# A change to a kernel

A Trainium2 kernel in raw Bass. Each change is traced through the code before it is run; then its result is given, and at the end why.

## The inputs

From the reference program:

~~~python
D_MODEL = 1024
BATCH = 1
SEQ = 256
DEPTH = 2
N_EVEN = (DEPTH + 1) // 2
N_ODD = DEPTH // 2
N_VRES = max(N_EVEN - 1, 0)
MIX_HALF = D_MODEL // 2
RW_WIDTH = MIX_HALF
RW_HEAD_DIM = 64
RW_HEADS = RW_WIDTH // RW_HEAD_DIM
RW_DECAY_RANK = 64
RW_ICLR_RANK = 64
RW_GATE_RANK = 128
RW_VRES_RANK = 32
RW_SHIFT_COLS = 3 * RW_WIDTH + RW_DECAY_RANK + RW_ICLR_RANK + RW_GATE_RANK
RW_SPLITS = (RW_WIDTH, 2 * RW_WIDTH, 3 * RW_WIDTH, 3 * RW_WIDTH + RW_DECAY_RANK,
             3 * RW_WIDTH + RW_DECAY_RANK + RW_ICLR_RANK)
RW_LN_EPS = 64e-5
POOL_WIDTH = MIX_HALF
POOL_WINDOWS = (2, 4, 8, 16)
POOL_GROUPS = len(POOL_WINDOWS)
POOL_GROUP_DIM = POOL_WIDTH // POOL_GROUPS
EVEN_IN = RW_SHIFT_COLS + POOL_WIDTH
EVEN_MIX = RW_WIDTH + POOL_WIDTH
DA_WIDTH = MIX_HALF
DA_HEAD_DIM = 64
DA_VALUE_DIM = 2 * DA_HEAD_DIM
DA_HEADS = DA_WIDTH // DA_VALUE_DIM
DA_QK_COLS = DA_HEADS * 2 * DA_HEAD_DIM
ROPE_THETA = 10000.0
Q_BLOCK = 128
SUBLN_EPS = 1e-5
S5_WIDTH = MIX_HALF
def setup_inputs(seed=0):
    out = dict(first_inputs(seed))
    for name, value in second_inputs(seed + 1).items():
        if name != "x":
            out[name + "_2"] = value
    return out
def setup_inputs(seed=0):
    import zlib
    import numpy as np
    out = dict(_drawn_inputs(seed))
    spreads = {}
    factors = {'rw_a0': 2.94,
     'rw_ln_g': 3.434,
     'rw_ln_b': 2.908,
     'da_q_norm': 4.146,
     'da_k_norm': 6.255,
     'da_lam_q1': 3.899,
     'da_lam_k1': 5.083,
     'da_subln': 4.423,
     's5_a_re': 64.0,
     's5_a_im': 24.928,
     's5_log_step': 23.016,
     's5_b_re': 25.064,
     's5_b_im': 30.112,
     's5_c_re': 25.528,
     's5_c_im': 28.512,
     'moe_b_group': 3.385,
     'moe_b_expert': 3.596,
     'conv_b_2': 3.132,
     'd_skip_2': 6.34,
     'ssd_norm_w_2': 4.168,
     'norm_ffn_w_2': 2.98,
     'final_norm_w_2': 8.259}
    for name, (base, spread) in spreads.items():
        noise = np.random.default_rng([zlib.crc32(name.encode()), seed]).standard_normal(out[name].shape)
        drawn = base * np.exp(spread * noise) if base else spread * noise
        out[name] = jnp.asarray(drawn.astype(out[name].dtype))
    for name, factor in factors.items():
        out[name] = (out[name] * factor).astype(out[name].dtype)
    return out
~~~

## The kernel

This version passes the check below. Parts that the changes do not touch are left out, as marked.

~~~python
import math
from contextlib import ExitStack, contextmanager
import numpy as np
import concourse.bass as bass
from concourse import mybir
from concourse.alu_op_type import AluOpType as ALU
F32 = mybir.dt.float32
F32R = mybir.dt.float32r
ACT = mybir.ActivationFunctionType
AX = mybir.AxisListType
MUL, ADD, SUB, MAX, MIN = ALU.mult, ALU.add, ALU.subtract, ALU.max, ALU.min
T = 256
NSLOT = 6
FEW = 3
SLOT = 4096
NE = 32
NA = 21640
STAGES = ["even", "moe0", "odd", "moe1", "hyb0", "ffn0", "hyb1", "ffn1", "fin"]
# ... lines 19 to 26 left out
CAP = 32
# ... lines 28 to 37 left out
    for st in stages:
# ... lines 39 to 43 left out
        if st in ("moe0", "moe1"):
# ... lines 45 to 54 left out
        if st in ("hyb0", "hyb1"):
# ... lines 56 to 65 left out
        if st in ("ffn0", "ffn1"):
# ... lines 67 to 74 left out
def tile_table(chunks):
    tiles, first = [], {}
# ... lines 77 to 79 left out
        first[name] = len(tiles)
# ... lines 81 to 94 left out
class Signal:
    def __init__(self, k, sem):
        self.k, self.sem, self.n, self.total = k, sem, 0, 0
    def up(self, *names):
        self.n += 1
        for name in names:
            self.k.at[name] = (self.sem, self.n)
        return self.sem, 1
    def now(self):
        return self.sem, self.n
class Banks:
    def __init__(self, ps, order):
        self.ps, self.order = ps, list(order)
        self.clear()
        self.of = {}
# ... lines 110 to 116 left out
        self.of[name] = b
# ... lines 118 to 137 left out
def bc(v, shape):
    return v.broadcast_to(list(shape))
def half2(p):
    return p.rearrange("p (a b) -> p a b", a=2)
class Kernel:
    def __init__(self, nc, ctx, Wd, Pd, x_in, out_d, stages):
        self.stages, self.Wd, self.Pd, self.x_in, self.out_d = stages, Wd, Pd, x_in, out_d
        def sb(name, n, t=F32):
            return ctx.enter_context(nc.sbuf_tensor(name, [128, n], t))
        def sem(name):
            return ctx.enter_context(nc.semaphore(name))
        self.X = sb("x", 2048)[:, :].rearrange("p (t d) -> p t d", t=2)
# ... lines 150 to 152 left out
        self.FLAG = ctx.enter_context(nc.sbuf_tensor("flag", [128, 2], mybir.dt.int32))
        with nc.sbuf_tensor("arena", [128, NA], F32) as arena:
# ... lines 155 to 158 left out
        with nc.sbuf_tensor("ring2", [128, (NSLOT - FEW) * SLOT + 2048], F32) as ring2:
# ... lines 160 to 167 left out
        self.banks, self.low, self.high = (Banks(self.ps, range(*r)) for r in ((0, 8), (0, 4), (4, 8)))
# ... lines 169 to 174 left out
        self.sig = {(st, e): Signal(self, sem(f"{st}_{e}")) for st in stages for e in ("pe", "dve", "act", "pool")}
# ... lines 176 to 178 left out
        for _, k, n in self.chunks:
# ... lines 180 to 186 left out
        first = split[0] if split else len(self.chunks)
        self.slot, self.freed, self.landing, self.place, held, turn = [], [], {}, {}, {}, 0
        order, aside = list(range(NSLOT)), self.aside(sem)
        for i, (name, k, n) in enumerate(self.chunks):
            if name in aside:
                area, landed, freed = aside[name]
                self.slot.append((landed, area[:, 0:k * n]))
                self.freed.append(freed)
                self.landing[name] = (landed, 16)
                continue
# ... lines 197 to 203 stand in the diff
            was, nth = held.get(s, (None, 0))
            self.freed.append(was and "free " + was)
            if name == "moe0_g0_3" or (s == 2 and was == "lora"):
                self.freed[-1] = "even mixed3"
            held[s] = (name, nth + 1)
            r, o = (ring, s) if s < FEW else (ring2, s - FEW)
            self.slot.append((self.s_slot[s], r[:, o * SLOT:o * SLOT + k * n]))
# ... lines 211 to 214 left out
        for l in range(2):
            ends = [i for i, c in enumerate(self.chunks) if c[0].startswith(f"moe{l}")]
# ... lines 217 to 221 left out
    def aside(self, sem):
        out = {}
        for st, before, done in (("moe0", "even", "even mixed3"), ("moe1", "odd", "odd z3")):
            if st in self.stages:
# ... lines 226 to 230 left out
                out[st + "_r"] = (r, sem(f"s_{st}_r"), done if st == "moe1" else None)
# ... lines 232 to 235 left out
        for banks in (self.banks, self.low, self.high):
            banks.clear()
        self.cut = {"a": 0, "v": 0}
    def keep(self, name, of):
        b = of.of[name]
        self.banks.of[name] = b
        for banks in (self.banks, self.low, self.high):
            if b in banks.order:
                banks.held[b] = name
    def after(self, name):
        if self.counting:
            return self.s_in, 1
        return self.at[name]
    def landed(self, name):
        return self.landing[name]
    def chunk(self, name):
        i = self.index[name]
        return self.slot[i][1].rearrange("p (k n) -> p k n", k=self.chunks[i][1])
    def source(self, i, n=None):
        _, k, m = self.chunks[i]
        return self.Wd[self.offs[i]:self.offs[i] + 128 * k * m].rearrange("(p n) -> p n", p=128)
    def consts(self, name):
        o, n, _ = self.coffs[name]
# ... lines 259 to 261 left out
    def par(self, name, i=0, n=1):
        at = PT[name][0]
        return self.PP[:, at + i:at + i + n]
    def stage_before(self, st):
        i = self.stages.index(st)
        return self.stages[i - 1] if i else None
    def stage_after(self, st):
        return (self.stages[self.stages.index(st) + 1:] + [None])[0]
    def ends(self, st):
        return [(s.sem, s.total) for (name, _), s in self.sig.items() if name == st and s.total]
class Area:
    def __init__(self, of, at=0, end=NA):
        self.of, self.at, self.end = of, at, end
# ... lines 275 to 285 left out
    before = K.stage_before(st)
# ... lines 287 to 295 left out
def bank(K, pe, name, of=None):
    p, was = (of or K.banks).take(name)
    if was is not None:
        pe.wait_ge(*K.after(was + " read"))
    return p
# ... lines 301 to 303 left out
C1, C2, C3 = 6.28125, 0.0019350051879882812, 3.0199159819568e-07
# ... lines 305 to 307 left out
    b, buf = Box(), Area(K.CS_T, 1408, 1946)
    (b.lr, b.st, b.rho, b.th, b.ph, b.kf, b.sn, b.cs, b.nr, b.ni, b.de, b.cr, b.ci, b.tp) = (buf(16) for _ in range(14))
    b.lm = buf(8)
    b.mx, b.sm, b.sl, b.sd = buf(16), buf(16), buf(1), buf(4)
    buf = Area(K.AR, s5_top() - 2048)
# ... lines 313 to 315 left out
def reduce2pi(v, S, dst, src, k):
    v.tensor_scalar(k, src, 1.0 / (2 * math.pi), MAGIC, MUL, ADD).then_inc(*S.up())
    v.wait_ge(*S.now())
    v.tensor_scalar(k, k, MAGIC, None, SUB).then_inc(*S.up())
    v.wait_ge(*S.now())
    less2pi(v, S, dst, src, k)
def less2pi(v, S, dst, src, k):
    v.scalar_tensor_tensor(out=dst, in0=k, scalar=-C1, in1=src, op0=MUL, op1=ADD).then_inc(*S.up())
    v.wait_ge(*S.now())
    v.scalar_tensor_tensor(out=dst, in0=k, scalar=-C2, in1=dst, op0=MUL, op1=ADD).then_inc(*S.up())
    v.wait_ge(*S.now())
    v.scalar_tensor_tensor(out=dst, in0=k, scalar=-C3, in1=dst, op0=MUL, op1=ADD).then_inc(*S.up())
    v.wait_ge(*S.now())
    v.tensor_scalar(dst, dst, 3.1415925, -3.1415925, MIN, MAX).then_inc(*S.up())
    v.wait_ge(*S.now())
def absolute(v, S, dst, src, name):
    v.scalar_tensor_tensor(out=dst, in0=src, scalar=-1.0, in1=src, op0=MUL, op1=MAX).then_inc(*S.up(name))
def sincos_act(K, a, S, sn, cs, r, mag, reduced, name):
    a.wait_ge(*K.after(reduced))
    a.activation(sn, r, ACT.Sin).then_inc(*S.up())
    a.activation(cs, mag, ACT.Sin, bias=K.par("hpi"), scale=-1.0).then_inc(*S.up(name))
def s5_pre_dve(K, v, st):
    S, b = K.sig[st, "dve"], s5_bufs(K)
    lm = b.lm
    def own():
        v.wait_ge(*S.now())
# ... lines 342 to 348 left out
    v.tensor_reduce(lm[:, 0:2], b.AG[:, 0:2, 0:64], AX.X, ADD).then_inc(*S.up("s5 lam"))
# ... lines 350 to 352 left out
    v.tensor_scalar(lm[:, 4:5], lm[:, 4:5], LAM_INIT, None, SUB).then_inc(*S.up())
    v.tensor_scalar(b.lr, K.par("s5_re", 0, 16), -1e-4, None, MIN).then_inc(*S.up())
# ... lines 355 to 369 left out
    v.tensor_scalar(b.nr, b.nr, 1.0, None, SUB).then_inc(*S.up())
# ... lines 371 to 390 left out
    for q in range(4):
# ... lines 392 to 398 left out
        v.tensor_scalar(b.KF, b.KF, MAGIC, None, SUB).then_inc(*S.up())
# ... lines 400 to 405 left out
def s5_pre_act(K, a, st):
    S, b = K.sig[st, "act"], s5_bufs(K)
# ... lines 408 to 410 left out
    a.activation(b.st, K.par("s5_ls", 0, 16), ACT.Exp).then_inc(*S.up("s5 step"))
# ... lines 412 to 421 left out
def norm_bufs(K, st):
    b, late = Box(), st[:3] in ("hyb", "ffn", "fin")
    area = Area(K.AR, NA - 2056 if late else 2048)
    b.ss, b.xn = area(8), area(2, 1024)
    b.end = area.at
    return b
def half_ready(K, e, st, t, n):
    before = K.stage_before(st)
    e.wait_ge(*(K.after(f"{before} X{t}{n}") if before else (K.s_in, 32)))
def after_moe(K, st):
    return (K.stage_before(st) or "moe")[:3] == "moe"
def squares_act(K, a, st, t, n):
    S, b = K.sig[st, "act"], norm_bufs(K, st)
    half_ready(K, a, st, t, n)
    cs, ss = slice(n * 512, (n + 1) * 512), [b.ss[:, i:i + 1] for i in (2 * t, 2 * t + 1, 4 + t)]
    a.activation(b.xn[:, t, cs], K.X[:, t, cs], ACT.Square, accum_out=ss[n]).then_inc(*S.up())
    a.wait_ge(*S.now())
    if n == 0:
        a.activation(ss[2], ss[0], ACT.Identity, bias=K.par("eps6"), scale=1.0 / 1024).then_inc(*S.up())
    else:
        a.activation(ss[2], ss[1], ACT.Sqrt, bias=ss[2], scale=1.0 / 1024).then_inc(*S.up(f"{st} root{t}"))
def root_ready_act(K, a, st):
    S = K.sig[st, "act"]
    if not K.stage_before(st):
        a.wait_ge(K.s_in, 32)
    a.activation(K.par("spare"), K.par("one"), ACT.Sqrt).then_inc(*S.up())
def scale_act(K, a, st, t):
    S, b = K.sig[st, "act"], norm_bufs(K, st)
    a.wait_ge(*K.after(f"{st} rstd{t}"))
    a.activation(b.xn[:, t, 512:1024], K.X[:, t, 512:1024], ACT.Copy, scale=b.ss[:, 6 + t:7 + t]).then_inc(
        *S.up(f"{st} xa{t}"))
def norm_act(K, a, st):
# ... lines 454 to 457 left out
    if after_moe(K, st):
        squares_act(K, a, st, 1, 1)
        scale_act(K, a, st, 0)
    else:
        scale_act(K, a, st, 0)
        squares_act(K, a, st, 1, 1)
    scale_act(K, a, st, 1)
def rstd_dve(K, v, st, t):
    S, b = K.sig[st, "dve"], norm_bufs(K, st)
    v.wait_ge(*K.after(f"{st} root{t}"))
    v.reciprocal(b.ss[:, 6 + t:7 + t], b.ss[:, 4 + t:5 + t]).then_inc(*S.up(f"{st} rstd{t}"))
def norm_half_dve(K, v, st, t):
    if st == "fin":
        fin_half_dve(K, v, st, t)
        return
    S, b = K.sig[st, "dve"], norm_bufs(K, st)
    rstd_dve(K, v, st, t)
# ... lines 475 to 482 stand in the diff
    norm_half_dve(K, v, st, 1)
def norm_pe(K, pe, st):
    S, b, ident = K.sig[st, "pe"], norm_bufs(K, st), K.par("ident", 0, 128)
    of, p = K.high if K.stage_before(st) == "odd" else K.banks, {}
    for t in range(2):
        for k in range(0, 8, 2):
            name = f"{st} nT{k}"
            if t == 0:
                p[k] = bank(K, pe, name, of)
                K.keep(name, of)
            if k == 0:
                pe.wait_ge(*K.after(f"{st} xv{t}"))
            elif k == 4:
                pe.wait_ge(*K.after(f"{st} xa{t}"))
            for kk in (k, k + 1):
                o = (kk - k) * 256 + t * 128
                r = pe.transpose(p[k][:, o:o + 128], b.xn[:, t, kk * 128:(kk + 1) * 128], ident)
            if t:
                r.then_inc(*S.up(name))
def norm_T_dve(K, v, st):
    S, g = K.sig[st, "dve"], "g_" + st
    norm_dve(K, v, st)
    for k in (0, 4):
        p = K.banks[f"{st} nT{k}"]
        v.wait_ge(*K.after(f"{st} nT{k}"))
        v.tensor_scalar(K.HT[:, k, :], p[:, 0:256], K.par(g, k), None, MUL).then_inc(*S.up())
        v.tensor_scalar(K.HT[:, k + 1, :], p[:, 256:512], K.par(g, k + 1), None, MUL).then_inc(
            *S.up(f"{st} nT{k} read"))
def norm_T_act(K, a, st):
    S, g = K.sig[st, "act"], "g_" + st
    norm_act(K, a, st)
    for k in (2, 6):
        p = K.banks[f"{st} nT{k}"]
        a.wait_ge(*K.after(f"{st} nT{k}"))
        a.activation(K.HT[:, k, :], p[:, 0:256], ACT.Copy, scale=K.par(g, k)).then_inc(*S.up())
        a.activation(K.HT[:, k + 1, :], p[:, 256:512], ACT.Copy, scale=K.par(g, k + 1)).then_inc(
            *S.up(f"{st} nT{k} read"))
def wait_features(K, pe, st, k):
    if k % 2 == 0:
        pe.wait_ge(*K.after(f"{st} nT{k} read"))
def moe_bufs(K, st):
# ... lines 524 to 533 stand in the diff
    b.SG = [buf(512) for _ in range(2)]
    b.HI = [buf(512) for _ in range(2)]
    b.HTr = [buf(4, 128) for _ in range(2)]
    b.SC = [buf(2, 128) for _ in range(2)]
    b.YS = [K.AR[:, i:i + 1024].rearrange("p (a b) -> p a b", a=2) for i in (0, 1024)]
# ... lines 539 to 564 stand in the diff
            p = bank(K, pe, f"{st} x{q}{k0}")
            if k0 == 0:
                pe.wait_ge(*K.after(f"{st} onehot{q}"))
            for k in range(4):
                for t in range(2):
                    r = pe.matmul(p[:, k * 128:(k + 1) * 128], b.xn[:, t, (k0 + k) * 128:(k0 + k + 1) * 128],
# ... lines 571 to 585 stand in the diff
                for kk in range(2):
                    for j in range(4):
                        k = 2 * c + kk
                        r = pe.matmul(p[32 * j:32 * j + 32, :], xg[:, k, j * CAP:(j + 1) * CAP], w[:, kk * 4 + j, :],
                                      start=k == 0, stop=k == 7)
                r.then_inc(*S.up("free " + name, f"{st} {part}{q}"))
        p = bank(K, pe, f"{st} sT{q}")
        pe.wait_ge(*K.after(f"{st} weighed{q}"))
        for t in range(2):
            r = pe.transpose(p[:, t * 128:(t + 1) * 128], s[:, t, :], ident)
        r.then_inc(*S.up(f"{st} sT{q}"))
        p = bank(K, pe, f"{st} hT{q}")
        pe.wait_ge(*K.after(f"{st} u{q} read"))
        for k in range(4):
            r = pe.transpose(p[:, k * 128:(k + 1) * 128], b.HI[u][:, k * 128:(k + 1) * 128], ident)
# ... lines 601 to 606 stand in the diff
            name = f"{st}_d{q}_{k}"
            w = K.chunk(name)
            pe.wait_ge(*K.landed(name))
            for n in range(2):
                for j in range(4):
                    r = pe.matmul(ys[n][32 * j:32 * j + 32, :], b.HTr[u][:, k, j * CAP:(j + 1) * CAP],
                                  w[:, j, n * 512:(n + 1) * 512], start=k == 0, stop=k == 3)
            r.then_inc(*S.up("free " + name, f"{st} y{q}"))
        for t in range(2):
            for n in range(2):
                pe.wait_ge(*K.after(f"{st} y{q}{n} read"))
                p = bank(K, pe, f"{st} o{q}{n}{t}")
                pe.matmul(p, b.SC[u][:, t, :], b.YS[u][:, n, :], start=True, stop=True).then_inc(
                    *S.up(f"{st} o{q}{n}{t}"))
# ... lines 621 to 627 stand in the diff
    a.activation(b.p2, b.e2, ACT.Exp).then_inc(*S.up(st + " odds"))
    beside = s5_pre_act(K, a, st) if K.stage_after(st) == "odd" else iter(())
    for q in range(NE // 4):
        u = q % 2
        if q == NE // 4 - 1:
            flag = over_flag(K, a, st, l)
        a.wait_ge(*K.after(f"{st} g{q}"))
# ... lines 635 to 640 stand in the diff
        next(beside, None)
    over_act(K, a, st, l, flag)
def moe_dve(K, v, st):
# ... lines 644 to 702 stand in the diff
                        K.par("iota", 0, CAP).unsqueeze(1).unsqueeze(1).broadcast_to([128, 2, 4, CAP]),
                        ALU.is_equal).then_inc(*S.up(f"{st} onehot{q}"))
    def gathered(q):
        for k0 in (0, 4):
            v.wait_ge(*K.after(f"{st} x{q}{k0}"))
            v.tensor_tensor(b.XGs[q % 2][:, k0:k0 + 4, :],
                            K.banks[f"{st} x{q}{k0}"].rearrange("p (k n) -> p k n", k=4),
                            K.par("g_" + st, k0, 4).unsqueeze(2).broadcast_to([128, 4, 128]), MUL).then_inc(
                *S.up(f"{st} x{q}{k0} read"))
        own()
        v.tensor_tensor(b.SQs[q % 2], b.SQs[q % 2],
                        b.Gf[:, :, 4 * q:4 * q + 4].unsqueeze(3).broadcast_to([128, 2, 4, CAP]), MUL).then_inc(
# ... lines 715 to 717 left out
    v.tensor_reduce(b.gw, b.EX, AX.X, ADD).then_inc(*S.up())
    own()
    v.reciprocal(b.gw, b.gw).then_inc(*S.up())
    v.tensor_scalar(b.den, b.p2, 1.0, None, ADD).then_inc(*S.up())
    own()
    v.reciprocal(b.den, b.den).then_inc(*S.up())
    own()
    v.tensor_tensor(b.g1, b.gw, b.den, MUL).then_inc(*S.up())
# ... lines 726 to 746 stand in the diff
        if q == NE // 4 - 1:
            flag = over_flag(K, v, st, l)
        if q < NE // 4 - 1:
            own()
            one_hot(q + 1)
        v.wait_ge(*K.after(f"{st} u{q}"))
        v.wait_ge(*K.after(f"{st} g{q} read"))
# ... lines 754 to 780 left out
def over_flag(K, e, st, l):
    e.wait_ge(*K.after(st + " flag"))
    return e.value_load(K.FLAG[0:1, l:l + 1], min_val=0, max_val=1 << 20)
@contextmanager
def over_path(K, e, st, name, flag, hint=None):
# ... lines 786 to 795 left out
    dve, act, pe, _ = K.over[l]
# ... lines 797 to 800 left out
    b, (dve, act, done, dma), HT = over_bufs(K), K.over[l], K.HT
# ... lines 802 to 830 left out
def over_dve(K, v, st, l, flag):
    b, (done, act, pe, dma), G = over_bufs(K), K.over[l], kept_gates(K, l)
    with over_path(K, v, st, "dve", flag):
        for e in range(NE):
            v.wait_ge(act, e + 1)
            v.tensor_tensor(b.hi, K.ps[:, 4:8, 0:256], b.sg, MUL).then_inc(done, 1)
            for t in range(2):
                v.wait_ge(pe, 8 * e + 6 + 2 * t)
                v.scalar_tensor_tensor(out=K.X[:, t, :], in0=K.ps[:, 2 * t:2 * t + 2, :].rearrange("p n d -> p (n d)"),
                                       scalar=G[:, t, e:e + 1], in1=K.X[:, t, :], op0=MUL, op1=ADD).then_inc(done, 1)
        over_end(K, v, l)
def over_sp(K, sp, st, l):
    b, (dve, act, pe, dma) = over_bufs(K), K.over[l]
    first = K.index[st + "_g0_0"]
    with over_path(K, sp, st, "sp", over_flag(K, sp, st, l)):
        for e in range(NE):
# ... lines 847 to 849 left out
            for part, dst in ((0, b.wg), (4, b.wu), (8, b.wd)):
                for c in range(4):
                    o = K.offs[first + 12 * q + part + c]
                    src = K.Wd[o:o + 128 * SLOT].rearrange("(p k n) -> p k n", p=128, k=8 if part < 8 else 4)
                    if part < 8:
                        sp.dma_start(dst[:, 2 * c:2 * c + 2, :], src[:, j::4, :]).then_inc(dma, 16)
                    else:
                        sp.dma_start(dst[:, c, :], src[:, j, :]).then_inc(dma, 16)
# ... lines 858 to 863 left out
    b, cv, buf = Box(), K.consts("even_c"), Area(K.AR)
# ... lines 865 to 871 left out
    buf.at = base
# ... lines 873 to 908 left out
    h.G, h.G2T, h.GT, h.M1, h.M2, h.AT = h.H[0:6]
# ... lines 910 to 927 left out
def spread_heads(v, S, dst, src, mask, *names):
# ... lines 929 to 931 left out
    v.tensor_tensor(dst.rearrange("p c (h n) -> p c h n", h=2), s4, m4, MUL).then_inc(*S.up(*names))
def even_pe(K, pe, st):
    S, b = K.sig[st, "pe"], even_bufs(K)
# ... lines 935 to 937 left out
    def proj(i):
        pe.wait_ge(*K.landed(f"even_in{i}"))
        for j in range(0, 4 if i < 4 else 2, 2):
            for _ in proj_T_pe(K, pe, S, f"even_in{i}", j * 128, K.HT, 8, f"even u{i * 4 + j}", j == 2 or i == 4,
                               first=st if i == 3 and j == 0 else None):
# ... lines 943 to 954 left out
    pe.wait_ge(*K.landed("lora"))
# ... lines 956 to 979 left out
    def chunks(hp):
# ... lines 981 to 1002 left out
        for h, hf, nm in halves:
            p2 = bank(K, pe, nm + "C")
# ... lines 1005 to 1048 left out
        for h, hf, nm in halves:
            p, p2 = bank(K, pe, nm + "GX"), bank(K, pe, nm + "GT")
# ... lines 1051 to 1085 left out
        Vb, M2, AT, ST = (s.B[i] for i in (10, 4, 5, 13))
# ... lines 1087 to 1132 left out
def even_act(K, a, st):
    S, b = K.sig[st, "act"], even_bufs(K)
# ... lines 1135 to 1161 left out
    a.activation(b.TM2, b.TM2, ACT.Exp, scale=-0.5).then_inc(*S.up("even knorm"))
    proj(0)
    for g in (0, 2):
        a.wait_ge(*K.after(f"even p{g}"))
        for gg in range(2):
            a.activation(b.OT[:, 4 + g + gg, :], K.banks[f"even p{g}"][:, gg * 256:(gg + 1) * 256], ACT.Copy,
                         scale=K.par("pool_scale", g + gg)).then_inc(*S.up(f"even p{g} read"))
    proj(2)
    def chunks(hp):
# ... lines 1171 to 1177 left out
        a.activation(s.PV, s.PV, ACT.Exp, scale=-decay).then_inc(*S.up(f"even beside{hp}"))
        a.activation(s.PI, s.CU, ACT.Exp, scale=decay).then_inc(*S.up(f"even inverse{hp}"))
        a.activation(s.PT, s.CU, ACT.Exp, scale=-decay).then_inc(*S.up(f"even through{hp}"))
# ... lines 1181 to 1221 left out
        a.activation(b.RS[hp], K.banks[f"even var{hp}"][:, 0:256], ACT.Ln, bias=K.par("epsln"),
                     scale=1.0 / 64).then_inc(*S.up(f"even var{hp} read"))
# ... lines 1224 to 1228 left out
def even_dve(K, v, st):
    S, b = K.sig[st, "dve"], even_bufs(K)
    def own():
        v.wait_ge(*S.now())
    def tt(out, x, y, op, *names):
        v.tensor_tensor(out, x, y, op).then_inc(*S.up(*names))
    def spread(dst, src, mask, *names):
        spread_heads(v, S, dst, src, mask, *names)
    begin(K, v, st)
    norm_T_dve(K, v, st)
    def mix(f):
        M, U = b.M, b.U
# ... lines 1241 to 1249 left out
    src, dst = b.U[:, 14:18, :], W0
    v.wait_ge(*K.const_landed("even_c"))
    v.wait_ge(*K.after("even u16 read"))
    for lv in range(4):
# ... lines 1254 to 1258 left out
        src, dst = dst, (W1 if dst is W0 else W0)
# ... lines 1260 to 1292 left out
    def chunks(hp):
# ... lines 1294 to 1392 left out
        ST = s.B[13]
# ... lines 1394 to 1432 left out
    b.cosT, b.sinT, b.mask = cv[:, 0:256], cv[:, 256:512], cv[:, 512:768]
    b.RT, b.trow = cv[:, 768:896], cv[:, 896:1152]
    buf = Area(K.AR, 0, s5_top())
# ... lines 1436 to 1443 left out
    b.PR = []
# ... lines 1445 to 1454 left out
def proj_T_pe(K, pe, S, chunk, c0, rhs, n_k, name, freed, of=None, first=None):
# ... lines 1456 to 1474 left out
def odd_pe(K, pe, st):
    S, b = K.sig[st, "pe"], odd_bufs(K)
    ident, ones, ones64 = (K.par(n, 0, 128) for n in ("ident", "ones", "ones64"))
# ... lines 1478 to 1491 left out
        for part in range(2):
# ... lines 1493 to 1500 left out
        for i, (part, x) in enumerate(((0, b.TA), (1, b.TB), (1, b.Y[q % 2]), (0, b.Z[q % 2]))):
# ... lines 1502 to 1507 left out
        for _ in proj_T_pe(K, pe, S, f"odd_in{i}", j * 128, K.HT, 8, f"odd qk{i}{j}", j == 2, K.high):
# ... lines 1509 to 1516 left out
    def turn(i):
# ... lines 1518 to 1632 left out
def odd_act(K, a, st):
    S, b = K.sig[st, "act"], odd_bufs(K)
    def own():
        a.wait_ge(*S.now())
    if st not in K.stages[1:]:
        a.wait_ge(K.s_in, 32)
        for _ in s5_pre_act(K, a, st):
# ... lines 1640 to 1652 left out
    def rstd(i):
        for j in (0, 2):
# ... lines 1655 to 1657 left out
            a.activation(b.RS[:, j:j + 2, :], half2(K.high[f"odd qs{i}{j}"]), ACT.Ln, bias=K.par("eps6"),
                         scale=1.0 / 64).then_inc(*S.up(f"odd qs{i}{j} read"))
        own()
        a.activation(b.RS, b.RS, ACT.Exp, scale=-0.5).then_inc(*S.up(f"odd rs{i}"))
# ... lines 1662 to 1682 left out
    def head_rstd(j):
# ... lines 1684 to 1686 left out
        a.activation(b.RS[:, j:j + 2, :], half2(K.high[f"odd os{j}"]), ACT.Ln, bias=K.par("eps5"),
                     scale=1.0 / 128).then_inc(*S.up(f"odd os{j} read"))
# ... lines 1689 to 1710 left out
    a.activation(b.RS, b.RS, ACT.Tanh, scale=4 * GELU * 16 * 0.044715).then_inc(*S.up("odd tanh"))
# ... lines 1712 to 1733 left out
    S, b = K.sig[st, "dve"], odd_bufs(K)
    s = b.s
    def own():
        v.wait_ge(*S.now())
    def tt(out, x, y, op, *names):
        v.tensor_tensor(out, x, y, op).then_inc(*S.up(*names))
    if st not in K.stages[1:]:
        v.wait_ge(K.s_in, 32)
        for _ in s5_pre_dve(K, v, st):
# ... lines 1743 to 1886 left out
def split_tile(K, s):
    i, ks, cc, first, last = K.tiles[s]
# ... lines 1889 to 1893 left out
def cut_act(K, a, S, j):
    while K.cut["a"] <= j and K.cut["a"] < len(K.tiles):
        s = K.cut["a"]
        if K.tiles[s] is not None:
            name, w, hi, lo, first, last, double = split_tile(K, s)
# ... lines 1899 to 1904 left out
def cut_dve(K, v, S, j):
    while K.cut["v"] <= j and K.cut["v"] < len(K.tiles):
        s = K.cut["v"]
        if K.tiles[s] is not None:
            name, w, hi, lo, first, last, double = split_tile(K, s)
# ... lines 1910 to 1913 left out
def mm_cut(K, pe, S, out, j, name, first=None):
# ... lines 1915 to 1925 left out
def proj_pe(K, pe, S, j, name, fine=False, first=None):
    p = bank(K, pe, name)
    for n in range(2):
        for _ in mm_cut(K, pe, S, p[:, n * 256:(n + 1) * 256], j + n, name, None if n else first):
# ... lines 1930 to 1933 left out
def proj_beside(K, e, S, j, cut, todo=(), fine=False):
# ... lines 1935 to 1955 left out
    S, g = K.sig[st, "act"], "g_" + st
# ... lines 1957 to 1965 left out
        for kk in (k, k + 1):
# ... lines 1967 to 1970 left out
    S, g = K.sig[st, "dve"], "g_" + st
# ... lines 1972 to 1976 left out
        for kk in (k, k + 1):
# ... lines 1978 to 1985 left out
    b.cosT, b.sinT, b.tri = cv[:, 0:256], cv[:, 256:512], cv[:, 512:768]
# ... lines 1987 to 1992 left out
    buf = Area(K.AR)
    b.YH, b.YL = buf(16, 256, of=K.AR32), buf(16, 256, of=K.AR32)
    base = buf.at
    b.MG = buf(8, 256)
    buf.at = base
    r = b.ret = Box()
    r.T1, r.T2 = buf(2, 256), buf(2, 256)
# ... lines 2000 to 2006 left out
    buf.at = base
# ... lines 2008 to 2017 left out
    s.DT, s.CST, s.E1, s.E2 = (s.SQ[0:64, i, :] for i in range(4))
# ... lines 2019 to 2048 left out
def hyb_pe(K, pe, st):
    S, b = K.sig[st, "pe"], hyb_bufs(K, st)
    ones, ident = K.par("ones", 0, 128), K.par("ident", 0, 128)
# ... lines 2052 to 2063 left out
        for which in range(2):
# ... lines 2065 to 2149 left out
    def ssd_do(g):
        CV = s_.CVs[g % 2]
        def cum(hp):
# ... lines 2153 to 2200 left out
    for i in range(2):
        j = K.first_tile[f"{st}_wo{i}"]
        acc = [bank(K, pe, f"{st} wo{i}{t}") for t in range(2)]
        for kh in range(2):
# ... lines 2205 to 2208 left out
            for t in range(2):
                ts = slice(t * 128, (t + 1) * 128)
                for k in range(4):
                    kk = 4 * kh + k
# ... lines 2213 to 2217 left out
def hyb_act(K, a, st):
    S, b = K.sig[st, "act"], hyb_bufs(K, st)
    def own():
        a.wait_ge(*S.now())
# ... lines 2222 to 2227 left out
        for _ in range(later):
# ... lines 2229 to 2233 left out
        a.activation(o.RS, o.RS, ACT.Exp, scale=-0.5).then_inc(*S.up(f"{st} rs{name}"))
# ... lines 2235 to 2241 left out
        for which in range(2):
# ... lines 2243 to 2277 left out
    def gates(gn, dst):
        for i in range(2):
            c = K.first_tile[f"{st}_{gn}{i}"]
            for j in (0, 2):
                yield from proj_beside(K, a, S, c + j, cut_act)
                a.wait_ge(*K.after(f"{st} {gn}{i}{j}"))
                a.activation(dst[:, i * 4 + j:i * 4 + j + 2, :], half2(K.banks[f"{st} {gn}{i}{j}"]), ACT.Tanh,
                             scale=0.5).then_inc(*S.up(f"{st} {gn}{i}{j} read"))
# ... lines 2286 to 2302 left out
        a.activation(s_.E1, s_.E1, ACT.Exp, scale=-1.0).then_inc(*S.up())
        a.activation(s_.AE, b.alog, ACT.Exp).then_inc(*S.up())
        own()
        a.activation(s_.E1, s_.E1, ACT.Ln, bias=K.par("one")[0:64, :]).then_inc(*S.up(st + " dt log"))
# ... lines 2307 to 2342 left out
    def ssd_do(g):
        def cum(hp):
            se, p = s_.SE[hp % 2], K.banks[f"{st} cum{g}{hp}"]
            a.wait_ge(*K.after(f"{st} cum{g}{hp}"))
            for i in range(2):
                hh = 8 * g + 2 * hp + i
                a.activation(se[:, i, 0:256], p[:, i * 256:(i + 1) * 256], ACT.Relu, bias=s_.CS[:, 0, hh:hh + 1],
                             scale=-1.0).then_inc(*S.up())
                a.activation(se[:, i, 256:384], p[:, i * 256 + 128:(i + 1) * 256], ACT.Relu, bias=s_.CS[:, 1, hh:hh + 1],
                             scale=-1.0).then_inc(*S.up(f"{st} cum{g}{hp} read"))
# ... lines 2353 to 2378 left out
    S, b = K.sig[st, "dve"], hyb_bufs(K, st)
    def own():
        v.wait_ge(*S.now())
# ... lines 2382 to 2396 left out
        for which, dst, sc in ((0, r_.QRs[h % 2], 1.0), (1, r_.KRs[h % 2], 1.0 / 16)):
# ... lines 2398 to 2490 left out
        v.tensor_tensor(s_.EACH, K.par("ident", 0, 128)[0:64, 0:32], K.par("ident", 0, 128)[0:64, 32:64], ADD).then_inc(
            *S.up())
# ... lines 2493 to 2594 left out
    b, buf = Box(), Area(K.AR)
# ... lines 2596 to 2598 left out
def ffn_pe(K, pe, st):
    S, b = K.sig[st, "pe"], ffn_bufs(K)
# ... lines 2601 to 2603 left out
        for j, part in ((0, "g"), (2, "u")):
# ... lines 2605 to 2607 left out
    for i in range(11):
# ... lines 2609 to 2613 left out
        for t in range(2):
            ts = slice(t * 128, (t + 1) * 128)
            for n in range(2):
                o, cc = acc[t, n], slice(n * 512, (n + 1) * 512)
                for k in range(2):
                    kk = 2 * i + k
# ... lines 2620 to 2626 left out
    S, b = K.sig[st, "act"], ffn_bufs(K)
# ... lines 2628 to 2630 left out
        for _ in proj_beside(K, a, S, c, cut_act):
# ... lines 2632 to 2638 left out
        for _ in proj_beside(K, a, S, c + 2, cut_act):
# ... lines 2640 to 2648 left out
    S, b = K.sig[st, "dve"], ffn_bufs(K)
# ... lines 2650 to 2673 left out
def sp_program(K, sp):
    sp.dma_start(K.PP[:, :], K.Pd).then_inc(K.s_in, 16)
    sp.dma_start(K.X, K.x_in.rearrange("(t p) d -> p t d", p=128)).then_inc(K.s_in, 16)
    for i, (name, k, n) in enumerate(K.chunks):
# ... lines 2678 to 2681 left out
        landed, dst = K.slot[i]
# ... lines 2683 to 2698 left out
    S, b = K.sig[st, "dve"], norm_bufs(K, st)
# ... lines 2700 to 2713 left out
    for st in K.stages:
# ... lines 2715 to 2725 left out
    for st in K.stages:
# ... lines 2727 to 2739 left out
    for st in K.stages:
# ... lines 2741 to 2752 left out
def pool_program(K, g):
    if K.stages[0] + "_c" in K.coffs:
        load_consts(K, g, K.stages[0])
    for st in K.stages:
        nxt = K.stage_after(st)
# ... lines 2758 to 2764 left out
    o, n, _ = K.coffs[st + "_c"]
# ... lines 2766 to 2768 left out
        K = Kernel(nc, ctx, Wd, Pd, x_in, out_d, stages)
        for p in (pe_program, dve_program, act_program, pool_program, sp_program):
            p(K, Count())
        K.counting = False
# ... lines 2773 to 2862 left out
        for r, part in enumerate(("re", "im")):
# ... lines 2864 to 2923 left out
def pack_params(inp):
    o = np.zeros((128, NP), np.float32)
    def put(name, v):
        at, n = PT[name]
        o[:, at:at + n] = v
    for l in range(2):
# ... lines 2930 to 2932 left out
        put(f"g_ffn{l}", cols(inp["norm_ffn_w_2"][l]))
        put(f"rb{l}", brow(np.concatenate([inp["moe_b_group"][l], inp["moe_b_expert"][l]])))
    for name, key in (("mu", "rw_mu"), ("w0", "rw_w0"), ("a0", "rw_a0"), ("k_k", "rw_k_k"), ("k_a", "rw_k_a"),
                      ("r_k", "rw_r_k"), ("ln_g", "rw_ln_g"), ("ln_b", "rw_ln_b"), ("pool_scale", "pool_scale"),
                      ("s5_d", "s5_d"), ("subln", "da_subln")):
        put(name, cols(inp[key][0].reshape(-1)))
    put("qn", cols(np.concatenate([inp["da_q_norm"][0]] * 2)))
    put("kn", cols(np.concatenate([inp["da_k_norm"][0]] * 2)))
    for name, key in (("s5_re", "s5_a_re"), ("s5_im", "s5_a_im"), ("s5_ls", "s5_log_step")):
        put(name, cols(inp[key][0].reshape(-1)))
    put("eps6", 1e-6)
    put("eps5", 1e-5)
    put("epsln", 64e-5)
    put("one", 1.0)
    put("hpi", math.pi / 2)
    put("ident", np.eye(128))
# ... lines 2949 to 2955 stand in the diff
def pack(inputs, stages):
    table = chunk_table(stages) + [(name, 1, n) for name, n in const_table(stages)]
    W = np.empty((sum(128 * k * n for _, k, n in table),), np.float32)
    at = 0
    for name, k, n in table:
        size = 128 * k * n
        W[at:at + size].reshape(128, k, n)[...] = pack_chunk(name, inputs).reshape(128, k, n)
        at += size
    return W, pack_params(inputs)
def kernel(**inputs):
# ... lines 2966 to 2970 left out
    W, P = pack(inputs, STAGES)
# ... lines 2972 to 2978 left out
~~~

## The check

Each version is built for the chip and then run in the instruction-level simulator with its race detector on. The run must end, and the outputs must be finite and agree with the reference within bounds. A version can fail by a data race, a semaphore race, a deadlock, NaN or inf, wrong values, a read of memory that it has not written, or a refusal by the build. The simulator fills memory that was never written with NaN and refuses most reads of bytes that still belong to an earlier tile. The race detector takes semaphore waits and drains, with what follows from them, as order. Queue order serves between TensorE's matmuls and transposes, except in the row-tile case below; on another engine it does not order a compute instruction's write after an earlier compute instruction's read, whatever the distance. It also counts as data races, when nothing orders them, two engines on one PSUM bank and 32-partition quadrant, reads included; two matmuls from different row tiles of one tiling mode into one bank and quadrant; and two Pool instructions in which different Q7 cores both read or both write the same 16 partitions, the cores being counted from each operand's start partition. A wait on an engine's compute instruction covers its earlier compute instructions. Most reads of SBUF or PSUM bytes last written under another tensor's name are refused, padding included.

## Change 1, to the kernel above

~~~diff
--- before.py
+++ after.py
@@ -197,7 +197,7 @@
             if name == "moe0_g0_0":
                 order, turn = [3, 4, 5, 2, 0, 1], 0
             elif name == f"moe1_g{NE // 4 - 1}_0":
-                order, turn = [0, 1, 2, 4, 5, 3], 0
+                order, turn = [1, 3, 4, 2, 0, 5, 1, 2, 0, 4, 5, 3], 0
             elif i == first:
                 order, turn = list(range(FEW)), 0
             s, turn = order[turn % len(order)], turn + 1
@@ -475,8 +475,11 @@
     v.wait_ge(*S.now())
     v.tensor_scalar(b.xn[:, t, 0:512], K.X[:, t, 0:512], b.ss[:, 6 + t:7 + t], None, MUL).then_inc(*S.up(f"{st} xv{t}"))
 def next_half_dve(K, v, st):
-    if K.stage_after(st):
-        norm_half_dve(K, v, K.stage_after(st), 0)
+    nxt = K.stage_after(st)
+    if nxt:
+        if nxt[:3] == "moe":
+            scale_router_dve(K, v, nxt)
+        norm_half_dve(K, v, nxt, 0)
 def norm_dve(K, v, st):
     if after_moe(K, st):
         norm_half_dve(K, v, st, 0)
@@ -524,10 +527,11 @@
     b = norm_bufs(K, st)
     buf = Area(K.AR, b.end, s5_top())
     b.L = buf(2, 36)
-    b.EX, b.MG, b.CM = buf(2, 4), buf(2, 4), buf(2, 4)
-    b.PR = buf(2, 4, 8)
-    b.EL, b.M1, b.M2, b.C8, b.W8 = (buf(2, 8) for _ in range(5))
-    b.gm, b.gw, b.e1, b.e2, b.p2, b.den, b.g1, b.g2 = (buf(2, 1) for _ in range(8))
+    b.EX, b.G4, b.CG, b.MG, b.E1, b.E2, b.DD = (buf(2, 4) for _ in range(7))
+    b.A1, b.C1, b.M1, b.L2, b.A2, b.C2, b.M2, b.W = (buf(2, 32) for _ in range(8))
+    b.gm, b.gw, b.e2, b.p2, b.den, b.g1, b.g2 = (buf(2, 1) for _ in range(7))
+    b.tot = buf(1)
+    b.seg8, b.seg4 = buf(8, 8), buf(2, 4)
     b.Gf, b.Sf, b.POS, b.GO = (buf(2, 32) for _ in range(4))
     b.SQs = [buf(2, 4, CAP) for _ in range(2)]
     b.XGs = [buf(8, 4 * CAP) for _ in range(2)]
@@ -539,26 +543,83 @@
     return b
 def kept_gates(K, l):
     return K.GS[:, l * 64:(l + 1) * 64].rearrange("p (t e) -> p t e", t=2)
+def scale_router_dve(K, v, st):
+    c = K.chunk(st + "_r")
+    v.wait_ge(*K.landed(st + "_r"))
+    v.tensor_tensor(c, c, K.par("g_" + st, 0, 8).unsqueeze(2).broadcast_to([128, 8, 36]), MUL).then_inc(
+        *K.sig[st, "dve"].up(st + " router"))
+def turn_pe(K, pe, st):
+    S, ident = K.sig[st, "pe"], K.par("ident", 0, 128)
+    of = K.high if K.stage_before(st) == "odd" else K.banks
+    for t in range(2):
+        for n in range(2):
+            name = f"{st} T{t}{n}"
+            p = bank(K, pe, name, of)
+            K.keep(name, of)
+            half_ready(K, pe, st, t, n)
+            for k in range(4):
+                r = pe.transpose(p[:, k * 128:(k + 1) * 128], K.X[:, t, (4 * n + k) * 128:(4 * n + k + 1) * 128], ident)
+            r.then_inc(*S.up(name))
+def turned(K, st, t, n):
+    return K.HT[:, 4 * n:4 * n + 4, t * 128:(t + 1) * 128], K.banks[f"{st} T{t}{n}"].rearrange("p (k n) -> p k n", k=4)
+def turn_dve(K, v, st):
+    S = K.sig[st, "dve"]
+    if after_moe(K, st):
+        scale_router_dve(K, v, st)
+        norm_half_dve(K, v, st, 0)
+    for n in range(2):
+        dst, src = turned(K, st, 0, n)
+        v.wait_ge(*K.after(f"{st} T0{n}"))
+        v.tensor_copy(dst, src).then_inc(*S.up(f"{st} T0{n} read"))
+    norm_half_dve(K, v, st, 1)
+def turn_act(K, a, st):
+    S = K.sig[st, "act"]
+    root_ready_act(K, a, st)
+    squares_act(K, a, st, 0, 0)
+    squares_act(K, a, st, 0, 1)
+    squares_act(K, a, st, 1, 0)
+    scale_act(K, a, st, 0)
+    squares_act(K, a, st, 1, 1)
+    for n in range(2):
+        dst, src = turned(K, st, 1, n)
+        a.wait_ge(*K.after(f"{st} T1{n}"))
+        a.activation(dst, src, ACT.Copy).then_inc(*S.up(f"{st} T1{n} read"))
+    scale_act(K, a, st, 1)
+def features_pe(K, pe, st):
+    S, b, ident = K.sig[st, "pe"], norm_bufs(K, st), K.par("ident", 0, 128)
+    for k in range(0, 8, 2):
+        p = bank(K, pe, f"{st} nT{k}")
+        for kk in (k, k + 1):
+            for t in range(2):
+                o = (kk - k) * 256 + t * 128
+                r = pe.transpose(p[:, o:o + 128], b.xn[:, t, kk * 128:(kk + 1) * 128], ident)
+        r.then_inc(*S.up(f"{st} nT{k}"))
+def features_act(K, a, st):
+    S, g = K.sig[st, "act"], "g_" + st
+    for k in range(0, 8, 2):
+        p = K.banks[f"{st} nT{k}"]
+        a.wait_ge(*K.after(f"{st} nT{k}"))
+        for kk, names in ((k, []), (k + 1, [f"{st} nT{k} read"])):
+            o = (kk - k) * 256
+            a.activation(K.HT[:, kk, :], p[:, o:o + 256], ACT.Copy, scale=K.par(g, kk)).then_inc(*S.up(*names))
 def moe_pe(K, pe, st):
     S, b, l = K.sig[st, "pe"], moe_bufs(K, st), int(st[-1])
     ident, ones, tri = (K.par(n, 0, 128) for n in ("ident", "ones", "tri"))
-    norm_pe(K, pe, st)
+    turn_pe(K, pe, st)
     c = K.chunk(st + "_r")
-    pe.wait_ge(*K.landed(st + "_r"))
+    pe.wait_ge(*K.after(st + " router"))
     for t in range(2):
         p = bank(K, pe, f"{st} r{t}")
         for k in range(8):
-            if t == 0:
-                wait_features(K, pe, st, k)
+            if k % 4 == 0:
+                pe.wait_ge(*K.after(f"{st} T{t}{k // 4} read"))
             r = pe.matmul(p[:, 0:36], K.HT[:, k, t * 128:(t + 1) * 128], c[:, k, :], start=k == 0, stop=k == 7)
         r.then_inc(*S.up(f"{st} r{t}", f"free {st}_r"))
     p = bank(K, pe, st + " pos")
     pe.wait_ge(*K.after(st + " chosen"))
     pe.matmul(p[:, 0:32], tri, b.Sf[:, 0, :], start=True, stop=True)
     pe.matmul(p[:, 32:64], ones, b.Sf[:, 0, :], start=True, stop=False)
-    pe.matmul(p[:, 32:64], tri, b.Sf[:, 1, :], start=False, stop=True)
-    pe.matmul(p[:, 64:96], ones, b.Sf[:, 0, :], start=True, stop=False)
-    pe.matmul(p[:, 64:96], ones, b.Sf[:, 1, :], start=False, stop=True).then_inc(*S.up(st + " pos"))
+    pe.matmul(p[:, 32:64], tri, b.Sf[:, 1, :], start=False, stop=True).then_inc(*S.up(st + " pos"))
     def gather(q):
         s = b.SQs[q % 2].rearrange("p t e c -> p t (e c)")
         for k0 in (0, 4):
@@ -571,15 +632,19 @@
                                   s[:, t, :], start=t == 0, stop=t == 1)
             r.then_inc(*S.up(f"{st} x{q}{k0}"))
     gather(0)
+    p = bank(K, pe, st + " tot")
+    pe.matmul(p[:, 0:32], ones, b.Sf[:, 0, :], start=True, stop=False)
+    pe.matmul(p[:, 0:32], ones, b.Sf[:, 1, :], start=False, stop=True).then_inc(*S.up(st + " tot"))
     for q in range(NE // 4):
         u = q % 2
         if q == NE // 4 - 1:
             flag, hint = over_flag(K, pe, st, l), pe.mark_branch_hint_location()
         s, xg = b.SQs[u].rearrange("p t e c -> p t (e c)"), b.XGs[u]
-        pe.wait_ge(*K.after(f"{st} x{q}4 read"))
         for part in "gu":
             p = bank(K, pe, f"{st} {part}{q}")
             for c in range(4):
+                if part == "g" and c % 2 == 0:
+                    pe.wait_ge(*K.after(f"{st} x{q}{2 * c} read"))
                 name = f"{st}_{part}{q}_{c}"
                 w = K.chunk(name)
                 pe.wait_ge(*K.landed(name))
@@ -601,6 +666,8 @@
         r.then_inc(*S.up(f"{st} hT{q}"))
         if q < NE // 4 - 1:
             gather(q + 1)
+        if q == 1:
+            features_pe(K, pe, st)
         ys = [bank(K, pe, f"{st} y{q}{n}") for n in range(2)]
         pe.wait_ge(*K.after(f"{st} hT{q} read"))
         for k in range(4):
@@ -621,7 +688,7 @@
     over_pe(K, pe, st, l, flag, hint)
 def moe_act(K, a, st):
     S, b, l = K.sig[st, "act"], moe_bufs(K, st), int(st[-1])
-    norm_T_act(K, a, st)
+    turn_act(K, a, st)
     a.wait_ge(*K.after(st + " groups"))
     a.activation(b.EX, b.EX, ACT.Exp).then_inc(*S.up())
     a.wait_ge(*K.after(st + " second"))
@@ -635,6 +702,8 @@
         a.activation(b.SG[u], K.banks[f"{st} g{q}"], ACT.Silu).then_inc(*S.up(f"{st} g{q} read"))
         a.wait_ge(*K.after(f"{st} sT{q}"))
         a.activation(b.SC[u], half2(K.banks[f"{st} sT{q}"][:, 0:256]), ACT.Copy).then_inc(*S.up(f"{st} sT{q} read"))
+        if q == 1:
+            features_act(K, a, st)
         next(beside, None)
         a.wait_ge(*K.after(f"{st} y{q}"))
         a.activation(b.YS[u][:, 0, :], K.banks[f"{st} y{q}0"], ACT.Copy).then_inc(*S.up(f"{st} y{q}0 read"))
@@ -644,59 +713,78 @@
     S, b, l = K.sig[st, "dve"], moe_bufs(K, st), int(st[-1])
     def own():
         v.wait_ge(*S.now())
-    norm_T_dve(K, v, st)
+    turn_dve(K, v, st)
+    v.memset(b.seg8, 1.0).then_inc(*S.up())
+    v.memset(b.seg4, 1.0).then_inc(*S.up())
+    own()
+    v.memset(b.seg8[:, :, 0:1], 0.0).then_inc(*S.up())
+    v.memset(b.seg4[:, :, 0:1], 0.0).then_inc(*S.up())
     for t in range(2):
         v.wait_ge(*K.after(f"{st} r{t}"))
-        v.tensor_tensor(b.L[:, t, :], K.banks[f"{st} r{t}"][:, 0:36], K.par(f"rb{l}", 0, 36), ADD).then_inc(
-            *S.up(f"{st} r{t} read"))
-    own()
-    def first(mask, cum, n):
-        for t in range(2):
-            v.tensor_tensor_scan(cum[:, t, :], mask[:, t, :], mask[:, t, :], 0.0, MAX, MAX).then_inc(*S.up())
-        own()
-        v.tensor_copy(mask[:, :, 0:1], cum[:, :, 0:1]).then_inc(*S.up())
-        v.tensor_tensor(mask[:, :, 1:n], cum[:, :, 1:n], cum[:, :, 0:n - 1], SUB).then_inc(*S.up())
-        own()
-    def spread(dst, w, *names):
-        d = dst.rearrange("p t (g j) -> p t g j", g=4)
-        for t in range(2):
-            v.tensor_tensor(d[:, t], b.MG[:, t, :].unsqueeze(2).broadcast_to([128, 4, 8]),
-                            w[:, t, :].unsqueeze(1).broadcast_to([128, 4, 8]), MUL).then_inc(*S.up(*names))
-    v.tensor_reduce(b.gm, b.L[:, :, 0:4], AX.X, MAX).then_inc(*S.up())
-    own()
-    v.tensor_tensor(b.EX, b.L[:, :, 0:4], bc(b.gm, [128, 2, 4]), SUB).then_inc(*S.up())
-    own()
-    v.tensor_scalar(b.MG, b.EX, 0.0, None, ALU.is_ge).then_inc(*S.up(st + " groups"))
-    own()
-    first(b.MG, b.CM, 4)
-    v.tensor_tensor(b.PR, b.L[:, :, 4:36].rearrange("p t (g j) -> p t g j", g=4),
-                    b.MG.unsqueeze(3).broadcast_to([128, 2, 4, 8]), MUL).then_inc(*S.up())
-    own()
-    v.tensor_reduce(b.EL, b.PR.rearrange("p t g j -> p t j g"), AX.X, ADD).then_inc(*S.up())
-    own()
-    v.tensor_reduce(b.e1, b.EL, AX.X, MAX).then_inc(*S.up())
-    own()
-    v.tensor_tensor(b.EL, b.EL, bc(b.e1, [128, 2, 8]), SUB).then_inc(*S.up())
-    own()
-    v.tensor_scalar(b.M1, b.EL, 0.0, None, ALU.is_ge).then_inc(*S.up())
-    own()
-    first(b.M1, b.C8, 8)
-    v.scalar_tensor_tensor(out=b.EL, in0=b.M1, scalar=-1e30, in1=b.EL, op0=MUL, op1=ADD).then_inc(*S.up())
-    own()
-    v.tensor_reduce(b.e2, b.EL, AX.X, MAX).then_inc(*S.up(st + " second"))
-    own()
-    v.tensor_tensor(b.M2, b.EL, bc(b.e2, [128, 2, 8]), ALU.is_ge).then_inc(*S.up())
-    own()
-    first(b.M2, b.C8, 8)
-    v.tensor_tensor(b.W8, b.M1, b.M2, ADD).then_inc(*S.up())
-    own()
-    spread(b.Sf, b.W8, st + " chosen")
-    own()
+        if t == 0:
+            own()
+        v.scalar_tensor_tensor(out=b.L[:, t, :], in0=K.banks[f"{st} r{t}"][:, 0:36], scalar=norm_bufs(K, st).ss[:, 6 + t:7 + t],
+                               in1=K.par(f"rb{l}", 0, 36), op0=MUL, op1=ADD).then_inc(*S.up(f"{st} r{t} read"))
+    def by_group(x):
+        return x.rearrange("p t (g j) -> p t g j", g=4)
+    def flat(x):
+        return x.rearrange("p t e -> p (t e)")
+    def each(x):
+        return x.unsqueeze(3).broadcast_to([128, 2, 4, 8])
+    L4, L8 = b.L[:, :, 0:4], by_group(b.L[:, :, 4:36])
+    A1, M1, L2, A2, M2 = (by_group(x) for x in (b.A1, b.M1, b.L2, b.A2, b.M2))
+    own()
+    v.tensor_reduce(b.E1, L8, AX.X, MAX).then_inc(*S.up())
+    top1 = S.now()
+    v.tensor_reduce(b.gm, L4, AX.X, MAX).then_inc(*S.up())
+    topg = S.now()
+    v.wait_ge(*top1)
+    v.tensor_tensor(A1, L8, each(b.E1), ALU.is_ge).then_inc(*S.up())
+    mask1 = S.now()
+    v.wait_ge(*topg)
+    v.tensor_tensor(b.G4, L4, bc(b.gm, [128, 2, 4]), ALU.is_ge).then_inc(*S.up())
+    maskg = S.now()
+    v.wait_ge(*mask1)
+    v.tensor_tensor_scan(flat(b.C1), flat(b.seg8.rearrange("p (t g) j -> p t (g j)", t=2)), flat(b.A1), 0.0, MUL, ADD).then_inc(*S.up())
+    count1 = S.now()
+    v.wait_ge(*maskg)
+    v.tensor_tensor_scan(flat(b.CG), flat(b.seg4), flat(b.G4), 0.0, MUL, ADD).then_inc(*S.up())
+    countg = S.now()
+    v.wait_ge(*count1)
+    v.scalar_tensor_tensor(out=b.M1, in0=b.C1, scalar=1.0, in1=b.A1, op0=ALU.is_equal, op1=MUL).then_inc(*S.up())
+    first1 = S.now()
+    v.wait_ge(*countg)
+    v.scalar_tensor_tensor(out=b.MG, in0=b.CG, scalar=1.0, in1=b.G4, op0=ALU.is_equal, op1=MUL).then_inc(*S.up())
+    firstg = S.now()
+    v.wait_ge(*first1)
+    v.scalar_tensor_tensor(out=L2, in0=M1, scalar=-1e30, in1=L8, op0=MUL, op1=ADD).then_inc(*S.up())
+    rest = S.now()
+    v.tensor_tensor(b.EX, L4, bc(b.gm, [128, 2, 4]), SUB).then_inc(*S.up(st + " groups"))
+    v.wait_ge(*rest)
+    v.tensor_reduce(b.E2, L2, AX.X, MAX).then_inc(*S.up())
+    top2 = S.now()
+    v.wait_ge(*firstg)
+    v.tensor_tensor(M1, M1, each(b.MG), MUL).then_inc(*S.up())
+    v.wait_ge(*top2)
+    v.tensor_tensor(A2, L2, each(b.E2), ALU.is_ge).then_inc(*S.up())
+    mask2 = S.now()
+    v.tensor_tensor(b.DD, b.E2, b.E1, SUB).then_inc(*S.up())
+    apart = S.now()
+    v.wait_ge(*mask2)
+    v.tensor_tensor_scan(flat(b.C2), flat(b.seg8.rearrange("p (t g) j -> p t (g j)", t=2)), flat(b.A2), 0.0, MUL, ADD).then_inc(*S.up())
+    count2 = S.now()
+    v.tensor_tensor(by_group(b.W), A2, each(b.MG), MUL).then_inc(*S.up())
+    in_group = S.now()
+    v.wait_ge(*apart)
+    v.tensor_tensor(b.DD, b.DD, b.MG, MUL).then_inc(*S.up())
+    v.wait_ge(*in_group)
+    v.scalar_tensor_tensor(out=b.M2, in0=b.C2, scalar=1.0, in1=b.W, op0=ALU.is_equal, op1=MUL).then_inc(*S.up())
+    own()
+    v.tensor_tensor(b.Sf, b.M1, b.M2, ADD).then_inc(*S.up(st + " chosen"))
+    v.tensor_reduce(b.e2, b.DD, AX.X, ADD).then_inc(*S.up(st + " second"))
     pos = K.banks[st + " pos"]
     v.wait_ge(*K.after(st + " pos"))
-    v.tensor_tensor(b.POS, half2(pos[:, 0:64]), b.Sf, MUL).then_inc(*S.up())
-    own()
-    v.tensor_scalar(b.POS, b.POS, 1.0, None, SUB).then_inc(*S.up())
+    v.tensor_tensor(b.POS, half2(pos[:, 0:64]), b.Sf, MUL).then_inc(*S.up(st + " pos read"))
     own()
     def one_hot(q):
         v.tensor_tensor(b.SQs[q % 2], b.POS[:, :, 4 * q:4 * q + 4].unsqueeze(3).broadcast_to([128, 2, 4, CAP]),
@@ -726,21 +814,20 @@
     own()
     v.tensor_tensor(b.g2, b.g1, b.p2, MUL).then_inc(*S.up())
     own()
-    v.tensor_tensor(b.M1, b.M1, bc(b.g1, [128, 2, 8]), MUL).then_inc(*S.up())
-    v.tensor_tensor(b.M2, b.M2, bc(b.g2, [128, 2, 8]), MUL).then_inc(*S.up())
-    own()
-    v.tensor_tensor(b.W8, b.M1, b.M2, ADD).then_inc(*S.up())
-    own()
-    spread(b.Gf, b.W8)
-    v.tensor_reduce(b.e1[:, 0, :], pos[:, 64:96], AX.X, MAX).then_inc(*S.up(st + " pos read"))
-    own()
-    v.tensor_scalar(b.e1[:, 0, :], b.e1[:, 0, :], float(CAP), 0.0, SUB, MAX).then_inc(*S.up())
-    own()
-    v.tensor_copy(K.FLAG[:, l:l + 1], b.e1[:, 0, :]).then_inc(*S.up(st + " flag"))
-    v.tensor_scalar(b.GO, b.POS, CAP - 0.5, None, ALU.is_ge).then_inc(*S.up())
+    v.tensor_tensor(b.M1, b.M1, bc(b.g1, [128, 2, 32]), MUL).then_inc(*S.up())
+    v.tensor_tensor(b.M2, b.M2, bc(b.g2, [128, 2, 32]), MUL).then_inc(*S.up())
+    own()
+    v.tensor_tensor(b.Gf, b.M1, b.M2, ADD).then_inc(*S.up())
+    v.tensor_scalar(b.GO, b.POS, CAP + 0.5, None, ALU.is_ge).then_inc(*S.up())
     own()
     v.tensor_tensor(kept_gates(K, l), b.GO, b.Gf, MUL).then_inc(*S.up())
     gathered(0)
+    v.wait_ge(*K.after(st + " tot"))
+    v.tensor_reduce(b.tot, K.banks[st + " tot"][:, 0:32], AX.X, MAX).then_inc(*S.up(st + " tot read"))
+    own()
+    v.tensor_scalar(b.tot, b.tot, float(CAP), 0.0, SUB, MAX).then_inc(*S.up())
+    own()
+    v.tensor_copy(K.FLAG[:, l:l + 1], b.tot).then_inc(*S.up(st + " flag"))
     beside = s5_pre_dve(K, v, st) if K.stage_after(st) == "odd" else iter(())
     for q in range(NE // 4):
         u = q % 2
@@ -2949,7 +3036,7 @@
     put("ones", 1.0)
     r = np.arange(128)
     put("tri", r[:, None] <= r[None, :])
-    put("iota", np.arange(32))
+    put("iota", np.arange(1, 33))
     r = np.arange(128) // 64
     put("ones64", r[:, None] == r[None, :])
     return o
~~~

### Trace

1. Hunks in order.
 - Slots: the order list from `moe1_g7_0` on becomes 12 long.
 - `next_half_dve`: calls `scale_router_dve` before a moe stage.
 - `moe_bufs`: small buffers resized, with `seg8`, `seg4`, `tot` added.
 - New helpers: raw X is transposed into HT (banks `T{t}{n}`), the router chunk is scaled in place, and the nT features are made later.
 - `moe_pe`: `turn_pe` replaces `norm_pe`, a `tot` bank appears, the `x read` waits are split, and `features_pe` runs at q=1.
 - `moe_act`: `turn_act` replaces `norm_T_act`; `features_act` runs at q=1.
 - `moe_dve`: new routing arithmetic, the gate tail and the flag move.
 - `iota` becomes 1..32.

2. Slots. Chunks g7, u7, d7 number 12 and the list has 12 entries, two permutations of 0..5. Each load takes its free wait from `was, nth = held.get(s, ...)`, so the new permutation carries the right holder. Every holder is consumed before the newcomer, so no cycle appears.

3. Router scale. `v.wait_ge(*K.landed(st + "_r"))` precedes the in-place multiply, and PE waits `K.after(st + " router")`. Is it scaled twice? `turn_dve` scales only under `after_moe`, which is false after "even" and "odd", where `next_half_dve` has done it. Once only, provided those stages call it; the calls are left out.

4. Turning. PE waits `half_ready` for all four halves before r0, so the earlier stage's output banks have been read even where `K.high` is used for the T banks. DVE copies T00, T01 and ACT copies T10, T11. r0 waits T00/T01 read and r1 waits T10/T11 read. ACT's `scale_act(0)` needs rstd0, which DVE made before the T0 copies, and root1 from ACT precedes DVE's second half. No cycle. The scale by rstd is restored through `scalar=...ss[:, 6 + t:7 + t]`, with `own()` at t=0 after both halves.

5. Routing arithmetic. The scan gives seg*state + A, restarting at each 8 (64 columns) or 4 (8 columns). `C1 == 1` times A1 leaves the first maximum. L2 subtracts 1e30 there, E2 is the second value, and A2 is masked by MG. The in-place `M1` multiply comes after `v.wait_ge(*rest)`, so L2 has already read M1. e2 becomes the sum of (E2-E1)*MG, matching the old second minus first. Each read has a wait on its producer: DD on `apart`, W on `in_group`, CG on `countg`. The Trainium skill's Vector engine page says the pipeline drain does not make a same-engine read-after-write safe, and these waits supply the order.

6. Positions. POS is now 1-based and zero where unchosen; iota runs 1..32, so zero matches nothing. `CAP + 0.5` shifts with it. `tot` replaces pos columns 64:96, with its own start/stop group. The pos bank's second start clears bits only after the first group is complete. Values agree.

7. Banks, assuming rotation over eight. Every new name has a read signal: T, pos, tot, nT. At q=1 let g take p. Then u, sT, hT, x, x take p+1..p+5, nT takes p+6, p+7, p, p+1, y takes p+2, p+3, and o takes p+4.. . So o1 waits for x2 read. That is safe if DVE runs `gathered(2)` before the o additions, and PE's own order suggests it; the lines are left out. ACT's feature reads wait on nT, which PE issues without needing ACT's later y copies.

8. Space. Small buffers grow from 184 to 655 columns against `s5_top()`; that limit is not printed, so no total can be formed.

9. HT reuse. `features_act` writes HT after nT, which PE issues after the router matmuls, so the old readers are covered. The overflow path comes later, after bank takes that wait `nT read`.

10. Removed waits. The deleted `norm_pe` held `pe.wait_ge(*K.after(f"{st} xv{t}"))` and `pe.wait_ge(*K.after(f"{st} xa{t}"))`. Which later waits stand in for them before `gather(0)` reads `b.xn[:, t, (k0 + k) * 128:...]`? The left half is written by DVE, and the onehot0 wait covers it. The right half is written by ACT in `scale_act`, signal `xa{t}`.

11. xa0 precedes ACT's T10 and T11 copies, and r1 waits `T11 read`, so xa0 is covered. xa1 comes last in `turn_act`: the T11 copy, then `scale_act(K, a, st, 1)`. No printed wait names `xa1`. Before gather(0), PE waits on router, T reads, chosen and onehot0. DVE up to POS waits on ACT only through root1, which precedes xa1. The banks that x00 and x04 reuse wait on reads that do not follow xa1. For t=1, k0=4, PE reads xn[:,1,512:1024] while nothing in these waits follows ACT's write of it.

12. Could `odds` close it? ACT raises odds after xa1, and DVE must wait for it before `v.tensor_reduce(b.gw, b.EX, ...)`. `one_hot(0)` and that wait fall among the left-out lines 715 to 717, and their order is not visible. With one_hot first, onehot0 does not carry xa1. With the wait first it would. No printed line orders the pair. The gate waits exist for gw, and a design that starts the gather early has one_hot first.

13. Weighing. The arithmetic, slots and bank signals hold as far as printed. The exposed access is the gather's read of the ACT-written half for t=1 after the `xa` wait was dropped. Time would normally separate the two, but the detector takes only waits and drains, with what follows from them, as order. The forecast is a data race on xn in moe0 at gather(0), with the hidden order of two lines as the main chance of escape.

Verdict before the run: it fails with a data race (chance of passing: 27 in 100).

### Result

The version failed with a data race.

~~~text
RaceCondition: Single-core race (core 0)
READ(arena) without proper synchronization with prior op WRITE(arena) which is Activation instruction #164, but this READ is only synchronized with Activation instructions through #163.
Prior Instruction I-26154 : ACT Activation wait:S[moe0_dve]>=6 out=[dt.float32@arena_set+3592:[[21640, 128], [1, 512]]] in=[dt.float32@x_set+1536:[[2048, 128], [1, 512]], 0, dt.float32@arena_set+2055:[[21640, 128], [1, 1]], 0] func=ActivationFunctionType.Copy  update:S[moe0_act]++1
Current Instruction I-2856 :  PE Matmult out=[dt.float32@ps_set+512:[[4096, 128], [1, 128]]] in=[dt.float32@arena_set+5215:[[21640, 128], [1, 128]], dt.float32@arena_set+3592:[[21640, 128], [1, 128]]] start_tensor_calc=False stop_tensor_calc=True tile_size=(128, 128) tile_position=(0, 0) 
~~~

## Trying a fix

Steps 10 to 13 found it: Activation #164 is `scale_act(K, a, st, 1)`, writing `b.xn[:, 1, 512:1024]` at arena column 3592; the PE Matmult is `gather(0)` with k0=4, t=1, covered only through #163. PE must wait on `xa1` before `gather(0)`; that also covers later gathers and `features_pe`.

~~~diff
--- before.py
+++ after.py
@@ -632,4 +632,5 @@
                                   s[:, t, :], start=t == 0, stop=t == 1)
             r.then_inc(*S.up(f"{st} x{q}{k0}"))
+    pe.wait_ge(*K.after(f"{st} xa1"))
     gather(0)
     p = bank(K, pe, st + " tot")
~~~

The wait orders every later PE read of `xn` after ACT's last scaling write, in both moe stages. ACT reaches `xa1` from `root1`, `rstd1` and the T banks, none of which needs the gather, so no cycle arises and no count changes. Remaining risks lie in left-out lines: the bank rotation around `features_pe`, where o1 may wait on x2 reads, and the arena limit. They look smaller than the cured fault. Chance of passing: 87 in 100.

The patched version passed the check.

The run confirms that PE's wait on `xa1` closes the race, and no second fault showed; the patched version was not run on a chip. The patch cures the fault with a little more order than needed: placed before `gather(0)`, it also holds the k0=0 matmuls, which read only the left half of `xn`, so their possible overlap with ACT's last scaling is given up. The hunks of change 1 are not proven one by one.

## Why change 1 failed

A read of what another engine writes is safe only where waits or drains, direct or through other engines, order it after that write; a signal from the instruction before the write is too early.

In the passing kernel `norm_pe` protected these reads through `pe.wait_ge(*K.after(f"{st} xa{t}"))`, which PE met before the gather; change 1 drops that call from `moe_pe`, and the wait with it.

The Trainium skill's architecture page calls unsynchronised concurrent access to one memory a real hazard between independent engines. A chip therefore has no guarantee either: the long routing chain on DVE may give the write time to land, but it does not order it.

The trace in hindsight. The forecast before the run was right. Steps 10 and 11 decided it: they list the waits that go with the call of `norm_pe` (step 10 calls the function deleted, but only its call in `moe_pe` is gone) and single out `xn[:,1,512:1024]`.

Step 11 is false in "DVE up to POS waits on ACT only through root1": DVE also waits on `r1`, which PE issues after `T11 read`. That path reaches one instruction before `xa1`, so the conclusion stands.

Step 12 rested on left-out lines. The result settles it: `onehot0` did not carry `odds`, or the read would have been ordered after the write.

Step 8's 184 and 655 recount correctly; with `L` (72) and four 64-column buffers they put `SQs[0]` at 5087, so its t = 1 half starts at 5215, the matmul's other operand. Steps 2, 3, 7 and 9 lean partly on unseen lines; the patched version passed the check with them, which does not prove each.

To carry over. When a change removes waits, list each one and find, for every half and tile still read, what now orders the read after that exact write: a remaining or new wait, or a drain, directly or through other engines.
